# A change to a kernel

A Trainium2 kernel in Tile for eight cores. Each change is traced through the code before it is run; then its result is given, and at the end why.

## The inputs

From the reference program:

~~~python
D_MODEL = 1024
BATCH = 1
SEQ = 256
DEPTH = 1
CHUNK = 64
Q_BLOCK = 128
EPS = 1e-6
M_HEADS = 4
M_DK = 128
M_DV = 256
M_QK = M_HEADS * M_DK
M_V = M_HEADS * M_DV
CONV_W = 4
D_HEADS = 8
D_DH = 64
D_QK = D_HEADS * 2 * D_DH
D_V = D_HEADS * 2 * D_DH
X_HEADS = 4
X_DH = D_MODEL // X_HEADS
N_MEM = 256
N_EXPERTS = 32
TOP_K = 4
D_FF = D_MODEL
SWIGLU_LIMIT = 7.0
SWIGLU_ALPHA = 1.702
N_BRANCHES = 2
IN_SIZES = [M_QK, M_QK, M_V, M_V, 2 * M_HEADS, D_QK, D_QK, D_V, N_BRANCHES * D_MODEL]
N_IN = sum(IN_SIZES)
IN_SPLITS = np.cumsum(IN_SIZES[:-1]).tolist()
kernel_name = "hybrid_mlstm_diffattn_moe_stream_block"
_drawn_inputs = setup_float32
def setup_float32(seed: int = 0) -> dict:
    key = jax.random.key(0)
    ks = jax.random.split(key, 32)
    f32 = jnp.float32
    D, E, L = D_MODEL, N_EXPERTS, DEPTH
    def nrm(k, shape, scale):
        return jax.random.normal(k, shape, f32) * scale
    def gain(k, shape):
        return 1.0 + nrm(k, shape, 0.02)
    f_bias = jnp.broadcast_to(jnp.linspace(3.0, 6.0, M_HEADS, dtype=f32), (L, M_HEADS))
    b_if = jnp.concatenate([nrm(ks[3], (L, M_HEADS), 0.1), f_bias + nrm(ks[4], (L, M_HEADS), 0.1)], axis=-1)
    return {
        "x": nrm(ks[0], (BATCH, SEQ, D), 1.0),
        "mem": nrm(ks[1], (BATCH, N_MEM, D), 1.0),
        "norm_mix": gain(ks[2], (L, D)),
        "w_in": nrm(ks[5], (L, D, N_IN), D ** -0.5),
        "conv_w": nrm(ks[6], (L, CONV_W, 2 * M_QK), CONV_W ** -0.5),
        "b_if": b_if,
        "mlstm_gain": gain(ks[7], (L, M_HEADS, M_DV)),
        "diff_lambda": nrm(ks[8], (L, 4, D_DH), 0.1),
        "diff_gain": gain(ks[9], (L, 2 * D_DH)),
        "w_branch_m": nrm(ks[10], (L, M_V, D), M_V ** -0.5),
        "w_branch_d": nrm(ks[11], (L, D_V, D), D_V ** -0.5),
        "b_gate": nrm(ks[12], (L, N_BRANCHES * D), 0.1),
        "w_out": nrm(ks[13], (L, D, D), D ** -0.5),
        "norm_xattn": gain(ks[14], (L, D)),
        "norm_mem": gain(ks[15], (L, D)),
        "wq_x": nrm(ks[16], (L, D, D), D ** -0.5),
        "wkv_x": nrm(ks[17], (L, D, 2 * D), D ** -0.5),
        "wo_x": nrm(ks[18], (L, D, D), D ** -0.5),
        "norm_ffn": gain(ks[19], (L, D)),
        "w_router": nrm(ks[20], (L, D, E), D ** -0.5),
        "b_router": nrm(ks[21], (L, E), 0.01),
        "w_gu": nrm(ks[22], (L, E, D, 2 * D_FF), D ** -0.5),
        "b_gu": nrm(ks[23], (L, E, 2 * D_FF), 0.02),
        "w_dn": nrm(ks[24], (L, E, D_FF, D), D_FF ** -0.5),
        "b_dn": nrm(ks[25], (L, E, D), 0.02),
        "norm_final": gain(ks[26], (D,)),
    }
def setup_float32(seed=0):
    import zlib
    import numpy as np
    out = dict(_drawn_inputs(seed))
    spreads = {}
    factors = {'mlstm_gain': 2.921,
     'norm_xattn': 5.213,
     'norm_mem': 4.819,
     'b_router': 16.257,
     'b_gu': 21.649,
     'b_dn': 25.066,
     'norm_final': 7.897,
     'norm_ffn': 5.545}
    for name, (base, spread) in spreads.items():
        noise = np.random.default_rng([zlib.crc32(name.encode()), seed]).standard_normal(out[name].shape)
        drawn = base * np.exp(spread * noise) if base else spread * noise
        out[name] = __import__('jax').numpy.asarray(drawn.astype(out[name].dtype))
    for name, factor in factors.items():
        out[name] = (out[name] * factor).astype(out[name].dtype)
    return out
def setup_inputs():
    return {k: jnp.asarray(v).astype(jnp.bfloat16) for k, v in setup_float32(0).items()}
~~~

## The kernel

This version passes the check below. Parts that the changes do not touch are left out, as marked.

~~~python
import concourse.bass as bass
from concourse import mybir
AF = mybir.ActivationFunctionType
ALU = mybir.AluOpType
AX = mybir.AxisListType
F32 = mybir.dt.float32
BF = mybir.dt.bfloat16
HF = mybir.dt.float16
G = [list(range(8))]
EPS = 1e-6
CAP = 64
NEG = -1.0e30
MIDSZ = 56
EXPSZ = 138
AHEAD = 4
EARLYSZ = 74
GRP = ((0, 512), (512, 256), (768, 256))
def input_shard_spec():
    A = ("core_a", "core_b", "hbm")
    return {
        "w_gu": (None, A, None, None),
        "b_gu": (None, A, None),
        "w_dn": (None, A, None, None),
        "b_dn": (None, A, None),
        "w_branch_m": (None, None, A),
        "w_branch_d": (None, None, A),
        "w_out": (None, None, A),
        "wo_x": (None, None, A),
        "wq_x": (None, None, ("core_a", "core_b")),
        "w_router": (None, A, None),
    }
def kernel(tc, ins, outs):
    nc = tc.nc
    V, S, PE, GP = nc.vector, nc.scalar, nc.tensor, nc.gpsimd
    out = outs[0]
    def gather_all(dst, src, repeat=None, rearrange=None):
        kw = {"repeat": repeat} if repeat else {"rearrange": rearrange}
        if repeat == PMAJ:
            kw["sizes"] = {"k": 8}
        elif repeat == CMAJ:
            kw["sizes"] = {"c": 4}
        with tc.collective(replica_groups=G, shared_outs=[dst], sems=1) as cc:
            (recv,) = cc.sems
            inc = cc.remote_dma_broadcast_einops(dst, src, remote_sem=recv, **kw)
            cc.wait_inc(recv, inc, acquire=[dst])
    KMAJ = "R p f -> S p R f"
    CMAJ = "R (c r) f -> S r R c f"
    PMAJ = "R (q k) f -> S (R q) k f"
    with tc.sbuf_pool(name="const", bufs=1) as cp, tc.sbuf_pool(name="arena", bufs=1) as ar:
        def place(base, limit):
            pos = [base]
            def alloc(shape, dt, name):
                n = 1
                for s in shape[1:]:
                    n *= s
                n = (n * (4 if dt == F32 else 2) + 31) // 32 * 32
                t = ar.tile(shape, dt, name=name, offset=pos[0])
                pos[0] += n
                assert pos[0] <= limit, (name, pos[0], limit)
                return t
            return alloc, pos
        MID = MIDSZ * 1024
        TOP = MID + EXPSZ * 1024
        md, md_pos = place(0, MID)
        er, er_pos = place(TOP - EARLYSZ * 1024, TOP)
        w_in = ins["w_in"][0]
        xt = er([128, 2, 1024], BF, "xt")
        for j in range(2):
            nc.sync.dma_start(out=xt[:, j, :], in_=ins["x"][0, j * 128 : (j + 1) * 128, :])
        wif8 = er([128, 8, 8], BF, "wif8")
        rowsA = cp.tile([8, 128], BF, name="rowsA")
        nc.scalar.dma_start(out=rowsA[:], in_=ins["norm_mix"][0].rearrange("(k p) -> k p", p=128))
        bif8 = cp.tile([128, 8], BF, name="bif8")
        nc.scalar.dma_start(out=bif8[:], in_=ins["b_if"][0].partition_broadcast(128))
        nc.scalar.dma_start(out=wif8[:], in_=w_in[:, 3072:3080].rearrange("(k p) c -> p k c", p=128))
        mhalf = cp.tile([128, 2], F32, name="mhalf")
        GP.memset(mhalf[:], -0.5)
        warm = cp.tile([128, 2], F32, name="warm")
        S.activation(warm[:], mhalf[:], AF.Exp)
        pid = nc.sync.partition_id()
        pid_v = nc.vector.partition_id()
        h2 = pid // 2
        h2_v = pid_v // 2
        quad_v = pid_v // 4
        inq_v = nc.s_assert_within(pid_v - quad_v * 4, 0, 3, skip_runtime_bounds_check_because="pid mod 4")
        par_v = nc.s_assert_within(pid_v - h2_v * 2, 0, 1, skip_runtime_bounds_check_because="pid mod 2")
        def load_in(dst, off, n):
            nc.sync.dma_start(out=dst, in_=w_in[:, bass.ds(off, n)].rearrange("(k p) c -> p k c", p=128))
        w5 = [er([128, 8, 128], BF, f"w5_{g}") for g in range(3)]
        wqk = [er([128, 8, 128], BF, f"wqk_{g}") for g in range(2)]
        wvm = er([128, 8, 256], BF, "wvm")
        wom = er([128, 8, 128], BF, "wom")
        wgt = [er([128, 8, 128], BF, f"wgt_{g}") for g in range(2)]
        rowsB = cp.tile([20, 128], BF, name="rowsB")
        rowsD = cp.tile([8, 128], BF, name="rowsD")
        small = []
        def bcast(name, dram_row, n):
            t = cp.tile([128, n], BF, name=name)
            small.append((t[:], dram_row.partition_broadcast(128)))
            return t
        def one_small():
            if small:
                d, a = small.pop(0)
                nc.sync.dma_start(out=d, in_=a)
        for g in range(2):
            small.append((rowsD[4 * g : 4 * g + 4, :], ins["conv_w"][0][:, bass.ds(h2 * 128 + g * 512, 128)]))
        rowsG = cp.tile([1, 512], BF, name="rowsG")
        small.append((rowsG[:, 0:256], ins["diff_lambda"][0].flatten().unsqueeze(0)))
        small.append((rowsG[:, 256:384], ins["mlstm_gain"][0].flatten()[bass.ds(pid * 128, 128)].unsqueeze(0)))
        small.append((rowsG[:, 384:512], ins["diff_gain"][0:1, :]))
        small.append((rowsB[0:2, :], ins["b_gate"][0].rearrange("(g d) -> g d", g=2)[:, bass.ds(pid * 128, 128)]))
        small.append((rowsB[2:3, :], ins["norm_ffn"][0:1, bass.ds(pid * 128, 128)]))
        small.append((rowsB[3:4, :], ins["norm_xattn"][0:1, bass.ds(pid * 128, 128)]))
        small.append((rowsB[4:12, :], ins["norm_mem"][0].rearrange("(k p) -> k p", p=128)))
        small.append((rowsB[12:20, :], ins["norm_ffn"][0].rearrange("(k p) -> k p", p=128)))
        wr = cp.tile([128, 32], BF, name="wr")
        small.append((wr[:], ins["w_router"][0]))
        brb = bcast("brb", ins["b_router"][0], 32)
        rowsC = cp.tile([64, 128], BF, name="rowsC")
        small.append((rowsC[:], ins["b_gu"][0].rearrange("e (k p) -> (e k) p", p=128)))
        bdn = cp.tile([4, 1024], BF, name="bdn")
        small.append((bdn[:], ins["b_dn"][0]))
        rowsF = cp.tile([4, 256], BF, name="rowsF")
        small.append((rowsF[:], ins["norm_final"].rearrange("(c n) -> c n", c=4)))
        load_in(w5[0][:], pid * 128 + 3080, 128)
        load_in(w5[1][:], pid * 128 + 4104, 128)
        one_small()
        load_in(wqk[0][:], h2 * 128, 128)
        one_small()
        load_in(wqk[1][:], h2 * 128 + 512, 128)
        one_small()
# ... lines 132 to 145 left out
        def load_w(name, dram, n, pm=True):
            t = md([128, 8, n], BF, name)
            nc.sync.dma_start(out=t[:], in_=dram.rearrange("(p k) c -> p k c" if pm else "(k p) c -> p k c", p=128))
            one_small()
            return t
# ... lines 151 to 167 left out
                    pos = 0
                    wraps += 1
                ring.append((e, kind, k, pos, 2 if wraps else (1 if pos + sz > (EXPSZ - EARLYSZ) * 1024 else 0)))
                pos += sz
        sent = []
        def send(dst, src):
            if len(sent) % 2 == 0:
                one_small()
            d = nc.sync.dma_start(out=dst, in_=src)
            if len(sent) >= AHEAD:
                tc.add_manual_dep(d.ins, sent[-AHEAD].ins.name, mybir.DependencyInfo(mybir.DependencyClass.Sync, mybir.DependencyReason.DATA), reason="bounded DMA queue")
            sent.append(d)
        def stream(n):
            while ring and n:
                e, kind, k, o, _ = ring.pop(0)
                n -= 1
                if kind == 0:
                    t = ar.tile([128, 2048], BF, name=f"gu{e}_{k}", offset=MID + o)
                    for hf in range(2):
                        send(t[64 * hf : 64 * hf + 64, :], ins["w_gu"][0, e, k * 128 + 64 * hf : k * 128 + 64 * hf + 64, :])
                    gu_t[e][k] = t
                elif e == 3:
                    g = (0, 0, 0, 0, 1, 1, 2, 2)[k]
                    a, c0, n = 1024 // GRP[g][1], GRP[g][0], GRP[g][1]
                    r0 = 128 * a * (k if g == 0 else k % 2)
                    t = ar.tile([128, a, n], BF, name=f"dn{e}_{k}", offset=MID + o)
                    send(t[:], ins["w_dn"][0, e, r0 : r0 + 128 * a, c0 : c0 + n].rearrange("(a p) n -> p a n", p=128))
                    dn_t[e][k] = t
                else:
                    t = ar.tile([128, 1024], BF, name=f"dn{e}_{k}", offset=MID + o)
                    send(t[:], ins["w_dn"][0, e, k * 128 : (k + 1) * 128, :])
                    dn_t[e][k] = t
        stream(sum(1 for r in ring if r[4] == 0))
        sc = cp
        ident = cp.tile([128, 128], BF, name="ident")
        GP.memset(ident[:], 1.0)
        GP.affine_select(out=ident[:], in_=ident[:], compare_op=ALU.is_equal, fill=0.0, base=0, pattern=[[-1, 128]], channel_multiplier=1)
        ident32 = er([128, 128], F32, "ident32")
        GP.tensor_copy(ident32[:], ident[:])
        ones_f = cp.tile([128, 128], F32, name="ones_f")
        GP.memset(ones_f[:], 1.0)
        tri1 = er([128, 128], F32, "tri1")
        GP.affine_select(out=tri1[:], in_=ones_f[:], compare_op=ALU.is_ge, fill=0.0, base=0, pattern=[[1, 128]], channel_multiplier=-1)
        ones_b = cp.tile([128, 128], BF, name="ones_b")
        GP.memset(ones_b[:], 1.0)
        nones_r = er([1, 128], F32, "nones_r")
        GP.memset(nones_r[:], -1.0)
        zrow = er([1, 256], F32, "zrow")
        GP.memset(zrow[:], 0.0)
        tri = er([128, 128], F32, "tri")
        GP.memset(tri[:], 0.0)
        GP.affine_select(out=tri[:], in_=tri[:], compare_op=ALU.is_ge, fill=NEG, base=0, pattern=[[1, 128]], channel_multiplier=-1)
        def rsqrt(dst, src, n):
            V.tensor_scalar(out=dst, in0=src, scalar1=n * EPS, scalar2=None, op0=ALU.add)
            e = mhalf[0 : dst.shape[0], 0 : dst.shape[1]]
            GP.tensor_tensor(out=dst, in0=dst, in1=e, op=ALU.pow)
        def sig1(out_, t, num):
            V.scalar_tensor_tensor(out=out_, in0=t, scalar=1.0, in1=num, op0=ALU.add, op1=ALU.mult)
        with tc.psum_pool(name="ps1", bufs=1) as pp:
            def psum(shape, dt=F32, tag="p", bufs=2):
                return pp.tile(shape, dt, name=tag, tag=tag, bufs=bufs)
            def cols(rows, n, name):
                p = psum([128, n], BF, "tp", 1)
                PE.transpose(p[:], rows[:], ident[0:n, 0:n])
                t = cp.tile([128, n], F32, name=name)
                V.tensor_copy(t[:], p[:])
                return t
            junk = er([128, 1024], BF, "junk")
            junk2 = er([128, 1024], BF, "junk2")
            def norm_stats(src, nm):
                ss = sc.tile([128, 2], F32, name=nm + "_ss")
                V.scalar_tensor_tensor(out=junk2[:], in0=src[:, 0, :], scalar=1.0, in1=src[:, 0, :], op0=ALU.mult, op1=ALU.mult, accum_out=ss[:, 0:1])
                S.activation(junk[:], src[:, 1, :], AF.Square, accum_out=ss[:, 1:2])
                return ss
            def norm_rs(ss, nm):
                rs = sc.tile([128, 2], F32, name=nm + "_rs")
                rsqrt(rs[:], ss[:], 1024)
                return rs
            def norm_diag(rs, nm):
                dg = er([128, 2, 128], HF, nm + "_dg")
                for j in range(2):
                    V.tensor_scalar(out=dg[:, j, :], in0=identh[:], scalar1=rs[:, j : j + 1], scalar2=32.0, op0=ALU.mult, op1=ALU.mult)
                return dg
            def norm_T(src, dg, nm):
                T = er([128, 8, 256], HF, nm + "_T")
                pts = []
                for k2 in range(4):
                    pt = psum([128, 2, 256], F32, *(("nt", 2), ("att0", 1), ("nt", 2), ("att1", 1))[k2])
                    for kk in range(2):
                        k = 2 * k2 + kk
                        for j in range(2):
                            PE.matmul(pt[:, kk, j * 128 : (j + 1) * 128], lhsT=src[:, j, k * 128 : (k + 1) * 128], rhs=dg[:, j, :], start=True, stop=True)
                    pts.append(pt)
                return T, pts
            def norm_T_out(T, pts, gain, which):
                for k2 in which:
                    pt = pts[k2]
                    if k2 % 2 == 0:
                        V.tensor_tensor(out=T[:, 2 * k2 : 2 * k2 + 2, :], in0=pt[:], in1=gain[:, 2 * k2 : 2 * k2 + 2].unsqueeze(2).to_broadcast([128, 2, 256]), op=ALU.mult)
                    else:
                        for kk in range(2):
                            k = 2 * k2 + kk
                            S.activation(T[:, k, :], pt[:, kk, :], AF.Copy, scale=gain[:, k : k + 1])
            def proj_T(w, src_T, tag="pj"):
                p = psum([128, 256], F32, tag)
                for k in range(8):
                    PE.matmul(p[:], lhsT=w[:, k, :], rhs=src_T[:, k, :], start=(k == 0), stop=(k == 7))
                return p
            wrm = er([128, 512], BF, "wrm")
            V.memset(wrm[:], 0.0)
            def keep_warm(n, tag="tp", bufs=1):
                p = psum([128, 512], F32, tag, bufs)
                for _ in range(n):
                    PE.matmul(p[:], lhsT=wrm[:, 0:128], rhs=wrm[:], start=True, stop=True)
            stage1 = tc.manual_schedule(engines={mybir.EngineType.PE, mybir.EngineType.Activation, mybir.EngineType.DVE})
            stage1.__enter__()
            identh = cp.tile([128, 128], HF, name="identh")
# ... lines 285 to 292 left out
            bif32 = sc.tile([128, 2], F32, name="bif32")
# ... lines 294 to 303 left out
            gif = sc.tile([128, 2, 2], F32, name="gif")
            V.tensor_tensor(out=gif[:], in0=pif[:], in1=bif32[:].unsqueeze(1).to_broadcast([128, 2, 2]), op=ALU.add)
            fa = sc.tile([128, 2], F32, name="fa")
            V.scalar_tensor_tensor(out=fa[:], in0=gif[:, :, 1], scalar=-1.0, in1=gif[:, :, 1], op0=ALU.mult, op1=ALU.max)
            S.activation(fa[:], fa[:], AF.Exp, scale=-1.0)
            S.activation(fa[:], fa[:], AF.Ln, bias=1.0)
            lf = sc.tile([128, 2], F32, name="lf")
            qd = er([128, 256], HF, "qd")
# ... lines 312 to 318 left out
            for i in range(8):
                GP.tensor_scalar(out=cdg[:, i, :], in0=ident[:], scalar1=colD[:, i : i + 1], scalar2=None, op0=ALU.mult)
            V.scalar_tensor_tensor(out=lf[:], in0=gif[:, :, 1], scalar=0.0, in1=fa[:], op0=ALU.min, op1=ALU.subtract)
            zqk = er([128, 2, 260], HF, "zqk")
            GP.memset(zqk[:, :, 0:3], 0.0)
            p = proj_T(wqk[0], hT)
            S.copy(zqk[:, 0, 3:259], p[:])
            pB = psum([128, 2], F32, "sc", 1)
            PE.matmul(pB[:], lhsT=tri1[:], rhs=lf[:], start=True, stop=False)
            PE.matmul(pB[:, 1:2], lhsT=ones_f[:], rhs=lf[:, 0:1], start=False, stop=True)
            Bcol = sc.tile([128, 2], F32, name="Bcol")
            acol = sc.tile([128, 2], F32, name="acol")
# ... lines 331 to 339 left out
            def scores(j):
# ... lines 341 to 346 left out
                mx = sc.tile([128, 2], F32, name=f"dmx{j}")
# ... lines 348 to 352 left out
            def expo(j, ps_, mx):
                kv = 128 * (j + 1)
                ee = er([128, 2, 256], HF, f"dee{j}")
                sm = sc.tile([128, 2], F32, name=f"dsm{j}")
                for c in range(2):
                    S.activation(ee[:, c, 0:kv], ps_[c][:, 0:kv], AF.Exp, bias=mx[:, c : c + 1], scale=0.125, accum_out=sm[:, c : c + 1])
                return ee, sm
            sc1 = scores(1)
# ... lines 361 to 370 left out
            for j in range(2):
                PE.matmul(pm[:, 256 + j : 257 + j], lhsT=Mr[:, j * 128 : (j + 1) * 128], rhs=ones_f[0:1, 0:1], start=True, stop=True)
            ecol = sc.tile([128, 2], F32, name="ecol")
            V.tensor_tensor(out=ecol[:], in0=Bcol[:], in1=pm[:, 256:258], op=ALU.add)
            arg = er([128, 2, 128], F32, "darg")
            V.tensor_tensor(out=arg[:], in0=pm[:, 0:256].rearrange("p (a b) -> p a b", a=2), in1=tri[:].unsqueeze(1).to_broadcast([128, 2, 128]), op=ALU.add)
            sc0 = scores(0)
            Dm = er([128, 3, 128], F32, "Dm")
            S.activation(ecol[:], ecol[:], AF.Exp, scale=-1.0)
            S.activation(Dm[:, 0, :], arg[:, 0, :], AF.Exp, bias=acol[:, 0:1])
            S.activation(Dm[:, 1, :], pm[:, 128:256], AF.Exp, bias=acol[:, 0:1])
            S.activation(Dm[:, 2, :], arg[:, 1, :], AF.Exp, bias=acol[:, 1:2])
            e0 = expo(0, *sc0)
            dsc = [e0, e1]
            for g in range(2):
                th = er([128, 256], F32, f"cth{g}")
                S.activation(th[:], pcs[g][:], AF.Tanh, scale=0.5)
                o = er([128, 256], HF, f"qk{g}")
                sig1(o[:], th[:], pcs[g][:])
# ... lines 390 to 392 left out
            vext = er([128, 2, 257], HF, "vext")
            GP.memset(vext[:, :, 256:257], 1.0)
            go = er([128, 2, 128], F32, "go")
            vd = er([128, 2, 128], HF, "vd")
            pgn = psum([128, 512], F32, "tp", 1)
            PE.matmul(pgn[:], lhsT=ones_b[0:1, :], rhs=rowsG[:], start=True, stop=True)
            gains = sc.tile([128, 512], BF, name="gains")
            S.copy(gains[:], pgn[:])
            dl, mgain, dgain = gains[:, 0:256], gains[:, 256:384], gains[:, 384:512]
            mgh = sc.tile([128, 128], F32, name="mgh")
            GP.tensor_scalar(out=mgh[:], in0=mgain, scalar1=0.5, scalar2=None, op0=ALU.mult)
            lp = sc.tile([128, 2, 64], F32, name="lp")
            dl4 = dl.rearrange("p (a b c) -> p a b c", a=2, b=2)
            GP.tensor_tensor(out=lp[:], in0=dl4[:, :, 0, :], in1=dl4[:, :, 1, :], op=ALU.mult)
            dg8 = sc.tile([128, 128], F32, name="dg8")
            GP.tensor_scalar(out=dg8[:], in0=dgain, scalar1=0.8 * 128 ** 0.5, scalar2=None, op0=ALU.mult)
            pvs = []
            for j in range(2):
# ... lines 411 to 420 left out
            ls = sc.tile([128, 2], F32, name="ls")
            V.tensor_reduce(out=ls[:], in_=lp[:], axis=AX.X, op=ALU.add)
            S.activation(ls[:], ls[:], AF.Exp)
            Pm = er([128, 384], HF, "Pm")
            V.scalar_tensor_tensor(out=Pm[:], in0=pst[:], scalar=0.25 * 128 ** -0.5, in1=Dm[:].rearrange("p a b -> p (a b)"), op0=ALU.mult, op1=ALU.mult)
# ... lines 426 to 428 left out
            for j in range(2):
                S.activation(go[:, j, :], pvs[j][:, 384:512], AF.Tanh, scale=0.5)
                GP.tensor_tensor(out=go[:, j, :], in0=go[:, j, :], in1=mgh[:], op=ALU.mult)
                GP.tensor_tensor(out=go[:, j, :], in0=go[:, j, :], in1=mgh[:], op=ALU.add)
            nlam = sc.tile([128, 1], F32, name="nlam")
            V.tensor_scalar(out=nlam[:], in0=ls[:, 1:2], scalar1=ls[:, 0:1], scalar2=-0.2, op0=ALU.subtract, op1=ALU.add)
            paT = psum([128, 3, 128], HF, "tp", 1)
            aT = er([128, 3, 128], HF, "aT")
            for j in (1, 0):
# ... lines 438 to 443 left out
                aa = er([128, 256], HF, f"daa{j}")
                V.scalar_tensor_tensor(out=aa[:, 0:kv], in0=ee[:, 0, 0:kv], scalar=sm[:, 0:1], in1=t1[:, 0:kv], op0=ALU.mult, op1=ALU.add)
                for kk in range(j + 1):
                    b = 0 if j == 0 else 1 + kk
# ... lines 448 to 453 left out
            rd = sc.tile([128, 2, 4], F32, name="rd")
            s2 = sc.tile([128, 2, 2], F32, name="s2")
# ... lines 456 to 471 left out
            for j in range(2):
                S.activation(junkm[:], pns[j][:, 0:256], AF.Square, scale=rd[:, j, 0:1], accum_out=rd[:, j, 1:2])
            rsqrt(rd[:, :, 2], rd[:, :, 1], 256)
            for j in range(2):
                S.activation(junkm[:, 0:128], po[:, j, :], AF.Square, accum_out=s2[:, j, 0:1])
            rsqrt(s2[:, :, 1], s2[:, :, 0], 128)
            colB = cols(rowsB, 20, "colB")
            mT, mps = norm_T(mt, mdg, "m")
# ... lines 480 to 499 left out
            hbg = sc.tile([128, 2], F32, name="hbg")
            V.tensor_scalar(out=hbg[:], in0=colB[:, 0:2], scalar1=0.5, scalar2=None, op0=ALU.mult)
            tg = md([128, 2, 256], F32, "tg")
            for g in range(2):
                p = proj_T(wgt[g], hT)
                S.activation(tg[:, g, :], p[:], AF.Tanh, bias=hbg[:, g : g + 1], scale=0.5)
            pxo = psum([128, 2, 128], BF, "tp", 1)
            for j in range(2):
# ... lines 508 to 534 left out
            x1 = md([128, 256], F32, "x1")
            V.scalar_tensor_tensor(out=x1[:], in0=p[:], scalar=0.5, in1=xTo[:], op0=ALU.mult, op1=ALU.add)
            mine3 = md([128, 256], HF, "mine3")
            ag3 = md([128, 8, 256], HF, "ag3")
            ss3 = sc.tile([1, 256], F32, name="ss3")
            ag3s = sc.tile([8, 256], F32, name="ag3s")
# ... lines 541 to 557 left out
            gfo = sc.tile([128, 1], F32, name="gfo")
            V.tensor_scalar(out=gfo[:], in0=colB[:, 2:3], scalar1=32.0, scalar2=None, op0=ALU.mult)
            wrg = sc.tile([128, 32], F32, name="wrg")
# ... lines 561 to 564 left out
            rx = sc.tile([128, 2], F32, name="rx")
            prx = psum([128, 2], F32, "sc", 1)
            qx = m2([128, 2, 256], HF, "qx")
            for d in range(2):
# ... lines 569 to 571 left out
                if d == 0:
                    for j in range(2):
                        PE.matmul(prx[:, j : j + 1], lhsT=ag3s[:, j * 128 : (j + 1) * 128], rhs=ones_f[0:8, 0:1], start=True, stop=True)
                    rsqrt(rx[:], prx[:], 1024)
                    V.tensor_scalar(out=rx[:], in0=rx[:], scalar1=2.0, scalar2=None, op0=ALU.mult)
                if d == 0:
# ... lines 578 to 584 left out
            xmx = sc.tile([128, 2], F32, name="xmx")
            px = m2([128, 2, 256], HF, "px")
            xsm = sc.tile([128, 2], F32, name="xsm")
            for j in range(2):
                V.tensor_reduce(out=xmx[:, j : j + 1], in_=psx[j][:], axis=AX.X, op=ALU.max)
                V.scalar_tensor_tensor(out=xmx[:, j : j + 1], in0=xmx[:, j : j + 1], scalar=-1.0, in1=rx[:, j : j + 1], op0=ALU.mult, op1=ALU.mult)
                S.activation(px[:, j, :], psx[j][:], AF.Exp, bias=xmx[:, j : j + 1], scale=rx[:, j : j + 1], accum_out=xsm[:, j : j + 1])
            V.reciprocal(xsm[:], xsm[:])
            ptx = psum([128, 2, 256], HF, "tp", 1)
# ... lines 594 to 629 left out
            with tc.collective(replica_groups=G, shared_outs=[ag5l[:], ag5[:]], sems=2) as cc:
# ... lines 631 to 635 left out
                rs2 = sc.tile([128, 2], F32, name="rs2")
                agl = ag5l[:].rearrange("p r (j n) -> p j n r", j=2)
                V.tensor_reduce(out=rs2[:].unsqueeze(2), in_=agl[:, :, 32:33, :], axis=AX.X, op=ALU.add)
                rsqrt(rs2[:], rs2[:], 1024)
                cc.wait_inc(cc.sems[1], inc1, acquire=[ag5[:]])
            keep_warm(24)
            stage1.__exit__(None, None, None)
            ustr = cp.tile([128, 128], BF, name="ustr")
            GP.affine_select(out=ustr[:], in_=ones_b[:], compare_op=ALU.is_gt, fill=0.0, base=0, pattern=[[1, 128]], channel_multiplier=-1)
            iota = cp.tile([128, CAP], F32, name="iota")
            GP.iota(iota[:], pattern=[[1, CAP]], base=-256, channel_multiplier=0, allow_small_or_imprecise_dtypes=True)
            rsel = cp.tile([128, 2, 32], BF, name="rsel")
            rtmp = cp.tile([128, 128], mybir.dt.int32, name="rtmp")
            GP.iota(rtmp[:], pattern=[[-1, 128]], base=128, channel_multiplier=1)
            GP.memset(rsel[:], 0.0)
            rt2 = cp.tile([128, 128], mybir.dt.int32, name="rt2")
            V.tensor_scalar(out=rt2[:, 0:16], in0=rtmp[:, 0:16], scalar1=15, scalar2=None, op0=ALU.bitwise_and)
# ... lines 653 to 655 left out
            qsel = cp.tile([128, 128], F32, name="qsel")
            V.tensor_scalar(out=qsel[:], in0=rt2[:], scalar1=0.0, scalar2=None, op0=ALU.is_equal)
        MOELIM = md_pos[0] - 8 * 256 * 2 - 8 * 66 * 4
        mo, mo_pos = place(0, MOELIM)
        with tc.psum_pool(name="ps2", bufs=1) as pp:
            def psum(shape, dt=F32, tag="p", bufs=2):
                return pp.tile(shape, dt, name=tag, tag=tag, bufs=bufs)
            a2 = [mo([128, 2, g[1]], BF, f"a2{i}") for i, g in enumerate(GRP)]
            lsum = mo([128, 2, 33], F32, "lsum")
            V.tensor_reduce(out=lsum[:, :, 0:32], in_=agl[:, :, 0:32, :], axis=AX.X, op=ALU.add)
            lg = mo([128, 2, 32], F32, "lg")
            v8 = sc.tile([128, 2, 8], F32, name="v8")
            for j in range(2):
                V.scalar_tensor_tensor(out=lg[:, j, :], in0=lsum[:, j, 0:32], scalar=rs2[:, j : j + 1], in1=brb[:], op0=ALU.mult, op1=ALU.add)
                V.max(out=v8[:, j, :], in_=lg[:, j, :])
            lo = sc.tile([128, 2, 4], F32, name="lo")
            V.tensor_copy(lo[:], lg[:, :, bass.ds(pid_v * 4, 4)])
            mk = sc.tile([128, 2, 4], BF, name="mk")
# ... lines 674 to 678 left out
            posm = sc.tile([128, 8], F32, name="posm")
            V.scalar_tensor_tensor(out=posm[:], in0=mk[:].rearrange("p a b -> p (a b)"), scalar=-256.0, in1=ppos[:].rearrange("p a b -> p (a b)"), op0=ALU.mult, op1=ALU.add)
            Ps = mo([128, 8, CAP], HF, "Ps")
            V.tensor_tensor(out=Ps[:], in0=iota[:].unsqueeze(1).to_broadcast([128, 8, CAP]), in1=posm[:].unsqueeze(2).to_broadcast([128, 8, CAP]), op=ALU.is_equal)
# ... lines 683 to 686 left out
            nv0 = sc.tile([128, 2], F32, name="nv0")
            V.tensor_scalar(out=nv0[:].unsqueeze(2), in0=v8[:, :, 0:1], scalar1=-1.0, scalar2=None, op0=ALU.mult)
            e4 = sc.tile([128, 2, 8], F32, name="e4")
            s4 = sc.tile([128, 2], F32, name="s4")
            cb = sc.tile([128, 2, 4], F32, name="cb")
            tgT = mo([128, 8, 4 * CAP], HF, "tgT")
            for k2 in range(4):
# ... lines 694 to 697 left out
                for kk in range(2):
# ... lines 699 to 701 left out
                    else:
                        S.activation(tgT[:, k, :], pg[:, kk, :], AF.Copy, scale=gfff[:, k : k + 1])
            for j in range(2):
                S.activation(e4[:, j, 0:4], v8[:, j, 0:4], AF.Exp, bias=nv0[:, j : j + 1], accum_out=s4[:, j : j + 1])
                S.activation(e4[:, j, 4:8], lo[:, j, :], AF.Exp, bias=nv0[:, j : j + 1])
            V.reciprocal(s4[:], s4[:])
            for j in range(2):
                V.scalar_tensor_tensor(out=cb[:, j, :], in0=e4[:, j, 4:8], scalar=s4[:, j : j + 1], in1=mk[:, j, :], op0=ALU.mult, op1=ALU.mult)
            cbb = sc.tile([128, 2, 4], HF, name="cbb")
            V.tensor_copy(cbb[:], cb[:])
            Pw = mo([128, 8, 2, CAP], HF, "Pw")
            for o in range(2):
                GP.tensor_tensor(out=Pw[:, :, o, :], in0=Ps[:], in1=cbb[:].rearrange("p a b -> p (a b)").unsqueeze(2).to_broadcast([128, 8, CAP]), op=ALU.mult)
            pwT = mo([128, 4, 2, 128], HF, "pwT")
            ysb = [mo([128, 512], BF, f"ysb{a}") for a in range(3)]
# ... lines 717 to 722 left out
            cnt = sc.tile([1, 1], mybir.dt.int32, name="cnt")
            cntf = sc.tile([1, 1], F32, name="cntf")
# ... lines 725 to 729 left out
            def gate_up(e):
                pgt = [psum([128, 8, CAP], F32, "b", 4) for _ in range(2)]
                for h in range(2):
                    o = e * 16 + h * 8
                    PE.matmul(pgt[h][:], lhsT=rowsC[:], rhs=ident[0:64, o : o + 8].unsqueeze(2).to_broadcast([64, 8, CAP]), start=True, stop=False, skip_group_check=True)
                for k in range(8):
                    for f in range(16):
                        PE.matmul(pgt[f // 8][:, f % 8, :], lhsT=gu_t[e][k][:, f * 128 : (f + 1) * 128], rhs=tgT[:, k, e * CAP : (e + 1) * CAP], start=False, stop=(k == 7), skip_group_check=True)
                return pgt
            def swiglu(e, pgt, parts):
                gt, up, sg, act = gts[e % 2], ups[e % 2], sgs[e % 2], acs[e % 2]
                n = 8 // parts
                for i in range(parts):
                    f = slice(i * n, i * n + n)
                    V.tensor_scalar(out=gt[:, f], in0=pgt[0][:, f], scalar1=7.0, scalar2=None, op0=ALU.min)
                    S.activation(sg[:, f], gt[:, f], AF.Tanh, scale=0.851)
                    V.tensor_scalar(out=up[:, f], in0=pgt[1][:, f], scalar1=7.0, scalar2=-7.0, op0=ALU.min, op1=ALU.max)
                    V.scalar_tensor_tensor(out=up[:, f], in0=up[:, f], scalar=1.0, in1=gt[:, f], op0=ALU.add, op1=ALU.mult)
                    sig1(act[:, f], sg[:, f], up[:, f])
            selB = sc.tile([4, 4, CAP], BF, name="selB")
            GP.tensor_scalar(out=selB[:], in0=ident[0:4, 0:4].unsqueeze(2).to_broadcast([4, 4, CAP]), scalar1=2.0, scalar2=None, op0=ALU.mult)
            def down(e, each=None):
                py = psum([128, 512], F32, "y", 2)
                for hf in range(2):
                    PE.matmul(py[64 * hf : 64 * hf + 64, :], lhsT=selB[:, e, :], rhs=bdn[:, hf * 512 : (hf + 1) * 512], start=True, stop=False, skip_group_check=True)
                for k in range(8):
                    for hf in range(2):
                        PE.matmul(py[64 * hf : 64 * hf + 64, :], lhsT=acs[e % 2][:, k, :], rhs=dn_t[e][k][:, hf * 512 : (hf + 1) * 512], start=False, stop=(k == 7), skip_group_check=True)
                    if each:
                        each(k)
                S.activation(ysb[e][:], py[:], AF.Copy, scale=0.5)
            def scatter_prep():
                for e2 in range(2):
                    ptw = psum([128, 2, 256], HF, "y", 2)
                    for e in range(2):
                        for j in range(2):
                            PE.transpose(ptw[:, e, j * 128 : (j + 1) * 128], Pw[:, j * 4 + 2 * e2 + e].rearrange("p a b -> p (a b)"), identh[:])
                    for e in range(2):
                        V.tensor_copy(pwT[:, 2 * e2 + e].rearrange("p J (s q) -> p s J q", s=8), ptw[:, e].rearrange("p (s J q) -> p s J q", s=8, J=2))
            sel32 = sc.tile([128, 32], HF, name="sel32")
            x2own = mo([128, 8, 128], HF, "x2own")
            gfin = sc.tile([128, 256], BF, name="gfin")
            selF = sc.tile([4, 128], BF, name="selF")
            GP.tensor_copy(selF[:].rearrange("p (a b) -> p a b", a=4), ident[0:4, 0:4].unsqueeze(2).to_broadcast([4, 4, 32]))
            def own_rows():
                pgf = psum([128, 256], F32, "y", 2)
                PE.matmul(pgf[:], lhsT=selF[:], rhs=rowsF[:], start=True, stop=True)
                S.copy(gfin[:], pgf[:])
                V.tensor_copy(sel32[:], identh[:, bass.ds(inq_v * 32, 32)])
                V.tensor_copy(x2own[:], ag5[:, :, bass.ds(quad_v * 128, 128)])
            pas = [[None, None], [None, None]]
            def partial_init(J, tag, bufs):
                for hf in range(2):
                    pas[J][hf] = psum([128, 512], F32, tag, bufs)
            def scatter(e):
                for hf in range(2):
                    for J in range(2):
                        h = slice(64 * hf, 64 * hf + 64)
                        PE.matmul(pas[J][hf][:], lhsT=pwT[h, e, J, :], rhs=ysb[e][h, :], start=(e == 0), stop=(e == 3), skip_group_check=True)
# ... lines 789 to 802 left out
            posl = sc.tile([128, 2, 4], F32, name="posl")
            pose = sc.tile([128, 2], F32, name="pose")
            cbe = sc.tile([128, 2], F32, name="cbe")
            sele = sc.tile([64, 16], BF, name="sele")
            selBe = sc.tile([4, CAP], BF, name="selBe")
# ... lines 808 to 814 left out
            def more_tokens(e):
# ... lines 816 to 818 left out
                V.tensor_copy(sele[:], ident[0:64, bass.ds(e * 16, 16)])
                for j in range(2):
                    V.tensor_scalar(out=Pse[:, j, :], in0=iota[:], scalar1=pose[:, j : j + 1], scalar2=None, op0=ALU.is_equal)
                    V.tensor_scalar(out=Pge[:, j, :], in0=Pse[:, j, :], scalar1=rs2[:, j : j + 1], scalar2=32.0, op0=ALU.mult, op1=ALU.mult)
                    for o in range(2):
                        V.tensor_scalar(out=Pwe[:, j, o, :], in0=Pse[:, j, :], scalar1=cbe[:, j : j + 1], scalar2=None, op0=ALU.mult)
                pgt = [psum([128, 8, CAP], F32, "b", 4) for _ in range(2)]
                for k in range(8):
                    for j in range(2):
                        PE.matmul(pgt[0][:, k, :], lhsT=ag5[:, k, j * 128 : (j + 1) * 128], rhs=Pge[:, j, :], start=(k == 0 and j == 0), stop=(j == 1), skip_group_check=True)
                V.tensor_tensor(out=tgTe[:], in0=pgt[0][:], in1=gfff.unsqueeze(2).to_broadcast([128, 8, CAP]), op=ALU.mult)
                py = psum([128, 512], F32, "y", 2)
                ptw = psum([128, 256], HF, "y", 2)
                for j in range(2):
                    PE.transpose(ptw[:, j * 128 : (j + 1) * 128], Pwe[:, j].rearrange("p a b -> p (a b)"), identh[:])
                V.tensor_copy(pwTe[:].rearrange("p J (s q) -> p s J q", s=8), ptw[:].rearrange("p (s J q) -> p s J q", s=8, J=2))
                for h in range(2):
                    PE.matmul(pgt[h][:], lhsT=rowsC[:], rhs=sele[:, h * 8 : h * 8 + 8].unsqueeze(2).to_broadcast([64, 8, CAP]), start=True, stop=False, skip_group_check=True)
                with tc.For_i(0, 8, 1) as k:
                    nc.gpsimd.dma_start(out=wte[:], in_=ins["w_gu"][0, bass.ds(e, 1), bass.ds(k * 128, 128), :].rearrange("a p n -> p (a n)"))
                    V.tensor_copy(tke[:].unsqueeze(1), tgTe[:, bass.ds(k, 1), :])
                    for f in range(16):
                        PE.matmul(pgt[f // 8][:, f % 8, :], lhsT=wte[:, f * 128 : (f + 1) * 128], rhs=tke[:], start=False, stop=False, skip_group_check=True)
                swiglu(1, pgt, 1)
                for hf in range(2):
                    PE.matmul(py[64 * hf : 64 * hf + 64, :], lhsT=selBe[:], rhs=bdn[:, hf * 512 : (hf + 1) * 512], start=True, stop=False, skip_group_check=True)
                with tc.For_i(0, 8, 1) as k:
                    nc.gpsimd.dma_start(out=wte[:, 0:1024], in_=ins["w_dn"][0, bass.ds(e, 1), bass.ds(k * 128, 128), :].rearrange("a p n -> p (a n)"))
                    V.tensor_copy(tke[:].unsqueeze(1), acs[1][:, bass.ds(k, 1), :])
                    for hf in range(2):
                        PE.matmul(py[64 * hf : 64 * hf + 64, :], lhsT=tke[:], rhs=wte[:, hf * 512 : (hf + 1) * 512], start=False, stop=False, skip_group_check=True)
                S.activation(ysb[0][:], py[:], AF.Copy, scale=0.5)
                for hf in range(2):
                    h = slice(64 * hf, 64 * hf + 64)
                    for J in range(2):
                        PE.matmul(pas[J][hf][:], lhsT=pwTe[h, J, :], rhs=ysb[0][h, :], start=False, stop=False, skip_group_check=True)
            ALL = (mybir.EngineType.PE, mybir.EngineType.Activation, mybir.EngineType.DVE, mybir.EngineType.Pool, mybir.EngineType.SP)
            many = nc.values_load(cnt[0:1, 0:1], engines=ALL, min_val=0, max_val=256, skip_runtime_bounds_check_because="a count of 256 tokens")
            with tc.If(many > CAP):
                V.tensor_copy(posl[:].rearrange("p a b -> p (a b)"), posm[:])
                with tc.For_i(0, 3, 1):
                    V.tensor_scalar(out=posl[:], in0=posl[:], scalar1=-float(CAP), scalar2=None, op0=ALU.add)
                    with tc.For_i(0, 4, 1) as e:
                        more_tokens(e)
            stage2 = tc.manual_schedule(engines={mybir.EngineType.PE, mybir.EngineType.Activation, mybir.EngineType.DVE})
            stage2.__enter__()
            p3 = gate_up(3)
            own_rows()
            pf = psum([128, 256], F32, "y", 2)
            for c in range(4):
                o = pf[32 * c : 32 * c + 32, :]
                PE.matmul(o.rearrange("p (a b) -> p a b", a=2), lhsT=sel32[:], rhs=x2own[:, 2 * c : 2 * c + 2, :], start=True, stop=False, tile_position=(0, 32 * c), skip_group_check=True)
            swiglu(3, p3, 2)
            with tc.collective(replica_groups=G, shared_outs=[t[:] for t in a2], sems=3) as cc:
                incs = []
                pys = [psum([128, 512], F32, t, b) for t, b in (("b", 4), ("b", 4), ("y", 2))]
                def down_part(g, ks):
                    n = GRP[g][1]
                    a = 1024 // n
                    if ks[0] == 0:
                        PE.matmul(pys[g][0:64, 0:n], lhsT=selB[:, 3, :], rhs=bdn[:, GRP[g][0] : GRP[g][0] + n], start=True, stop=False, skip_group_check=True)
                    for k in ks:
                        h = slice(64 * (k % 2), 64 * (k % 2) + 64)
                        PE.matmul(pys[g][h, 0:n], lhsT=acs[1][:, k, :], rhs=dn_t[3][(0, 4, 6)[g] + k // a][:, k % a, :], start=(k == 1), stop=(k >= 6), skip_group_check=True)
                    if ks[-1] == 7:
                        S.activation(ysl[g][:], pys[g][:, 0:n], AF.Copy, scale=0.5)
                def scatter_part(g):
                    c0, n = GRP[g]
                    hf, cl = c0 // 512, slice(c0 % 512, c0 % 512 + n)
                    for J in range(2):
                        PE.matmul(pas[J][hf][:, cl], lhsT=pwT[:, 3, J, :], rhs=ysl[g][:], start=False, stop=True, skip_group_check=True)
                    V.tensor_copy(pout[g][:, 0, :], pas[0][hf][:, cl])
                    S.copy(pout[g][:, 1, :], pas[1][hf][:, cl])
                    incs.append(cc.remote_dma_broadcast_einops(a2[g][:], pout[g][:], remote_sem=cc.sems[g], rearrange="R (S q) j f -> S (R q) j f"))
                def fill(n, g):
                    for _ in range(n):
                        PE.matmul(pys[g][:, 0:256], lhsT=ident[:], rhs=gains[:, 0:256], start=True, stop=True, skip_group_check=True)
                down(2, lambda k: fill(1, 1) if k > 3 else None)
                down_part(0, range(2))
                fill(1, 1)
                down_part(0, range(2, 4))
                scatter(2)
                down_part(0, range(4, 6))
                fill(1, 1)
                down_part(0, range(6, 8))
                fill(1, 1)
                down_part(1, range(4))
                scatter_part(0)
                down_part(1, range(4, 8))
                down_part(2, range(4))
                scatter_part(1)
                down_part(2, range(4, 8))
                fill(3, 0)
                scatter_part(2)
                fill(4, 0)
                for g, (c0, n) in enumerate(GRP):
                    cc.wait_inc(cc.sems[g], incs[g], acquire=[a2[g][:]])
                    for c in range(c0 // 256, (c0 + n) // 256):
                        for j in range(2):
                            PE.matmul(pf[32 * c : 32 * c + 32, :], lhsT=rsel[:, j, :], rhs=a2[g][:, j, 256 * c - c0 : 256 * c - c0 + 256], start=False, stop=(j == 1), tile_position=(0, 32 * c), skip_group_check=True)
            stage2.__exit__(None, None, None)
            fs = sc.tile([128, 2], F32, name="fs")
            junkf = mo([128, 256], BF, "junkf")
            S.activation(junkf[:], pf[:], AF.Square, accum_out=fs[:, 0:1])
            t6 = mo([128, 256], F32, "t6")
            V.scalar_tensor_tensor(out=t6[:], in0=pf[:], scalar=32.0, in1=gfin[:], op0=ALU.mult, op1=ALU.mult)
            pq = psum([128, 1], F32, "pa", 2)
            PE.matmul(pq[:], lhsT=qsel[:], rhs=fs[:, 0:1], start=True, stop=True)
            rsqrt(fs[:, 1:2], pq[:], 1024)
            mine6 = [mo([128, 256], BF, f"mine6{i}") for i in range(2)]
            ag6 = [ar.tile([32, 8, 256], BF, name=f"ag6{i}", offset=MID + 4096 * i) for i in range(4)]
            with tc.collective(replica_groups=G, shared_outs=[t[:] for t in ag6], sems=4) as cc:
                incs = []
                for c in range(4):
                    if c == 0:
                        V.tensor_scalar(out=mine6[0][0:64, :], in0=t6[0:64, :], scalar1=fs[0:64, 1:2], scalar2=None, op0=ALU.mult)
                    elif c == 2:
                        S.activation(mine6[1][64:128, :], t6[64:128, :], AF.Copy, scale=fs[64:128, 1:2])
                    incs.append(cc.remote_dma_broadcast_einops(ag6[c][:], mine6[c // 2][32 * c : 32 * c + 32, :], remote_sem=cc.sems[c], repeat="R r f -> S r R f"))
                for c in range(4):
                    cc.wait_inc(cc.sems[c], incs[c], acquire=[ag6[c][:]])
            for c in range(4):
                (nc.sync, nc.scalar)[c % 2].dma_start(
                    out=out[0, :, 256 * c : 256 * c + 256].rearrange("(s r) d -> r s d", s=8),
                    in_=ag6[c][:],
                )
~~~

## The check

Each version is built for the chip and then run in the instruction-level simulator with its race detector on. The run must end, and the outputs must be finite and agree with the reference within bounds. A version can fail by a data race, a semaphore race, a deadlock, NaN or inf, wrong values, a read of memory that it has not written, or a refusal by the build. The simulator fills memory that was never written with NaN and refuses most reads of bytes that still belong to an earlier tile. Tile gives a tile its slot at its first write; tiles of one tag take their slots in the order in which the code first writes them, while other ready work may be reordered; a deadlock over slots is found when the kernel is built. The race detector takes semaphore waits and drains, with what follows from them, as order. Queue order serves between TensorE's matmuls and transposes, except in the row-tile case below; on another engine it does not order a compute instruction's write after an earlier compute instruction's read, whatever the distance. It also counts as data races, when nothing orders them, two engines on one PSUM bank and 32-partition quadrant, reads included; two matmuls from different row tiles of one tiling mode into one bank and quadrant; and two Pool instructions in which different Q7 cores both read or both write the same 16 partitions, the cores being counted from each operand's start partition. A wait on an engine's compute instruction covers its earlier compute instructions. Most reads of SBUF or PSUM bytes last written under another tensor's name are refused, padding included.

## Change 1, to the kernel above

~~~diff
--- before.py
+++ after.py
@@ -218,9 +218,7 @@
         GP.memset(tri[:], 0.0)
         GP.affine_select(out=tri[:], in_=tri[:], compare_op=ALU.is_ge, fill=NEG, base=0, pattern=[[1, 128]], channel_multiplier=-1)
         def rsqrt(dst, src, n):
-            V.tensor_scalar(out=dst, in0=src, scalar1=n * EPS, scalar2=None, op0=ALU.add)
-            e = mhalf[0 : dst.shape[0], 0 : dst.shape[1]]
-            GP.tensor_tensor(out=dst, in0=dst, in1=e, op=ALU.pow)
+            GP.tensor_scalar(out=dst, in0=src, scalar1=n * EPS, scalar2=-0.5, op0=ALU.add, op1=ALU.pow)
         def sig1(out_, t, num):
             V.scalar_tensor_tensor(out=out_, in0=t, scalar=1.0, in1=num, op0=ALU.add, op1=ALU.mult)
         with tc.psum_pool(name="ps1", bufs=1) as pp:
~~~

### Trace

1. The diff has one hunk, inside `rsqrt(dst, src, n)`.
   - Removed: `V.tensor_scalar(out=dst, in0=src, scalar1=n * EPS, scalar2=None, op0=ALU.add)`, a VectorE read of `src` and write of `dst`.
   - Removed: the slice `e = mhalf[...]` and `GP.tensor_tensor(out=dst, in0=dst, in1=e, op=ALU.pow)`, a Pool read and write of `dst`.
   - Added: `GP.tensor_scalar(out=dst, in0=src, scalar1=n * EPS, scalar2=-0.5, op0=ALU.add, op1=ALU.pow)`, a Pool read of `src` and write of `dst`.
   - No pool tag, semaphore, shape or offset is altered. `rsqrt` is a helper, so each of its call sites is altered.

2. Arithmetic. The old pair gives (src + n·EPS) ** (-0.5), the exponent coming from `GP.memset(mhalf[:], -0.5)`. The new line applies `op0` add with `scalar1`, then `op1` pow with `scalar2=-0.5`, in the same order. For n = 1024 the addend is 1.024e-3 in both forms. Sums of squares are nonnegative, so the base is positive. The value matches.

3. `mhalf` after the change. It keeps one printed reader, `S.activation(warm[:], mhalf[:], AF.Exp)`, and its memset stands before that. No printed read is left without a writer.

4. Operand memory, call by call. The new instruction hands `src` straight to the Pool engine, whereas formerly VectorE read it. Where does each `src` live?
   - `norm_rs`: `rsqrt(rs[:], ss[:], 1024)`, with `ss = sc.tile(...)` and `sc = cp`, the SBUF pool "const". SBUF, so legal on that count.
   - `rsqrt(rd[:, :, 2], rd[:, :, 1], 256)`: `rd = sc.tile([128, 2, 4], F32, name="rd")`, SBUF. Input and output are different columns of one tile, each a stride of 4 elements over two entries, with equal shapes [128, 2].
   - `rsqrt(s2[:, :, 1], s2[:, :, 0], 128)`: `s2` is from `sc`, SBUF, shapes [128, 2].
   - `rsqrt(rx[:], prx[:], 1024)`: `prx = psum([128, 2], F32, "sc", 1)`. The helper `psum` returns `pp.tile(...)` from `tc.psum_pool(name="ps1", bufs=1)`. This source is in PSUM.
   - `rsqrt(rs2[:], rs2[:], 1024)`: `rs2` is from `sc`, SBUF, in place.
   - `rsqrt(fs[:, 1:2], pq[:], 1024)`: `pq = psum([128, 1], F32, "pa", 2)` from the pool "ps2". This source is in PSUM too.
   Other call sites could stand on omitted lines; they are not needed here.

5. Does Pool have any route to `prx`? The matmuls `PE.matmul(prx[:, j : j + 1], lhsT=ag3s[...], rhs=ones_f[0:8, 0:1], ...)` for j = 0 and 1 put columns 0 and 1 into that PSUM tile. In the old form VectorE took them out to `rx` in SBUF, and Pool then touched only `rx` and `mhalf`, both SBUF. That evacuation was the removed first line. In the new form the Pool instruction's `in0` is `prx[:]` itself.
   The Trainium skill's page "PSUM — Partial Sum Buffer" states that GpSimd cannot touch PSUM at all, having no read or write port to it, and that a GpSimd instruction with a PSUM operand fails the back end's verifier. The call names `GP` explicitly, so the engine choice that Tile makes for engine-agnostic operations does not apply. The enclosing `if d == 0:` is a Python branch taken on the first trip of `for d in range(2)`, so the instruction is always emitted.

6. The second PSUM site repeats this: `PE.matmul(pq[:], lhsT=qsel[:], rhs=fs[:, 0:1], ...)` writes `pq`, then Pool would read it directly. It lies outside any runtime condition and is emitted in every build.

7. Order at the SBUF sites. The removed VectorE instruction waited on the producers of `src`: for `ss`, VectorE's `accum_out=ss[:, 0:1]` and ScalarE's `accum_out=ss[:, 1:2]`. Tile records the new Pool read of `ss` as a dependency on both and generates the semaphores. Readers of `rs`, such as `norm_diag`, followed a Pool write before and still do. The `manual_schedule` engines are PE, Activation and DVE; Pool is not among them before or after. No unordered pair shows in the printed lines at these sites.

8. Q7 cores. Input and output at each SBUF site start at partition 0 and span 128 partitions, so core k reads and writes the same 16 partitions for both operands. No cross-core pair arises.

9. Weighing. The arithmetic is equal and the SBUF sites keep their order and shapes. The two sites with `prx[:]` and `pq[:]` place a PSUM operand on a Pool instruction, which the hardware rules forbid whatever the schedule. This is met while the kernel is built, ahead of any race, NaN or numeric comparison. The forecast is a refusal by the build, first at `rsqrt(rx[:], prx[:], 1024)`.

Verdict before the run: the build refuses it (chance of passing: 3 in 100).

### Result

The version was refused by the build.

~~~text
AssertionError: tensor_scalar on nc.gpsimd: op0=add and op1=pow must each be one of bypass, add, subtract, mult, max, min, is_equal, is_gt, is_ge, is_le, is_lt, the Pool engine's TENSOR_SCALAR op set (neuron-cc: NCC_IXCG966 "Instruction engine check failed (Pool)"; a bit-vector op pair is a Vector-engine-only form there, NCC_IBIR766). not_equal and the bit-vector ops run on nc.vector.tensor_scalar; divide, pow, mod and abs_max on neither engine's tensor_scalar
~~~

## Trying a fix

The message refuses op0=add with op1=pow in tensor_scalar on nc.gpsimd: add is in the Pool set, pow is not, and VectorE's tensor_scalar has no pow either. The added line in rsqrt asks for that pair; the removed pow was a GP.tensor_tensor with the exponent -0.5 in mhalf. Which call site raised the message is not shown. A repair can keep the addition on Pool, as the change wants, and give pow back its tensor_tensor form. Reordering the two ops cannot help. A second fault, found in steps 5 and 6, would remain: prx and pq lie in PSUM, which Pool cannot read. Each has to be copied by VectorE into rx or fs[:, 1:2] first. Copying at these two places leaves the SBUF call sites wholly on Pool.

~~~diff
--- before.py
+++ after.py
@@ -219,5 +219,7 @@
         GP.affine_select(out=tri[:], in_=tri[:], compare_op=ALU.is_ge, fill=NEG, base=0, pattern=[[1, 128]], channel_multiplier=-1)
         def rsqrt(dst, src, n):
-            GP.tensor_scalar(out=dst, in0=src, scalar1=n * EPS, scalar2=-0.5, op0=ALU.add, op1=ALU.pow)
+            GP.tensor_scalar(out=dst, in0=src, scalar1=n * EPS, scalar2=None, op0=ALU.add)
+            e = mhalf[0 : dst.shape[0], 0 : dst.shape[1]]
+            GP.tensor_tensor(out=dst, in0=dst, in1=e, op=ALU.pow)
         def sig1(out_, t, num):
             V.scalar_tensor_tensor(out=out_, in0=t, scalar=1.0, in1=num, op0=ALU.add, op1=ALU.mult)
@@ -571,5 +573,6 @@
                     for j in range(2):
                         PE.matmul(prx[:, j : j + 1], lhsT=ag3s[:, j * 128 : (j + 1) * 128], rhs=ones_f[0:8, 0:1], start=True, stop=True)
-                    rsqrt(rx[:], prx[:], 1024)
+                    V.tensor_copy(rx[:], prx[:])
+                    rsqrt(rx[:], rx[:], 1024)
                     V.tensor_scalar(out=rx[:], in0=rx[:], scalar1=2.0, scalar2=None, op0=ALU.mult)
                 if d == 0:
@@ -923,5 +926,6 @@
             pq = psum([128, 1], F32, "pa", 2)
             PE.matmul(pq[:], lhsT=qsel[:], rhs=fs[:, 0:1], start=True, stop=True)
-            rsqrt(fs[:, 1:2], pq[:], 1024)
+            V.tensor_copy(fs[:, 1:2], pq[:])
+            rsqrt(fs[:, 1:2], fs[:, 1:2], 1024)
             mine6 = [mo([128, 256], BF, f"mine6{i}") for i in range(2)]
             ag6 = [ar.tile([32, 8, 256], BF, name=f"ag6{i}", offset=MID + 4096 * i) for i in range(4)]
~~~

Pool's tensor_scalar now carries add alone, and pow runs in the form that passed before. Both PSUM sources are read by VectorE at the places where it read them earlier, so the manual order and the release of their slots are unchanged. The two Pool instructions work on equal partitions from partition 0, and Tile orders them through dst. No tile is added. The remaining risk is a call of rsqrt on a left-out line with a PSUM source; the printed calls likely cover every norm. Chance of passing: 92 in 100.

The patched version passed the check.

The run confirms that the patched version passes the check; it was not run on a chip. The patch cures the refusal for the check and keeps the addition on Pool, but gives up the single instruction: the SBUF sites take two instructions, as before the change, and the two PSUM sites take three. The two `V.tensor_copy` hunks rest on the PSUM rule, as no run tested them alone. The try is too strict in saying that each source has to be copied by VectorE: a VectorE add straight from PSUM, as before the change, would also do. That the printed calls cover every norm is a guess at left-out lines.

## Why change 1 failed

The rule that decides comes from the message: Pool's `tensor_scalar` takes a fixed set of ops, whatever memory its operands lie in. Before the change, each op stood in a form that its engine accepts, and the VectorE instruction also took the two PSUM sources out to SBUF. The second rule, that Pool cannot read PSUM, is the PSUM page's; no run reached it.

On a chip. The build refuses this version, so no program exists and nothing reaches a chip.

The trace in hindsight. The forecast of a refusal was right, but its stated cause is not the one that the message reports: the trace decided on PSUM operands in steps 4 to 6 and again in step 9. Step 2 checked the arithmetic of `op1` and not whether Pool's `tensor_scalar` accepts it. Step 9 is false in "first at `rsqrt(rx[:], prx[:], 1024)`": the op check holds at any call, and the calls on `rd` and `s2` stand earlier in the code. Step 4's "SBUF, so legal on that count" limits itself to memory and stands. The fault at `prx` and `pq` is real by the PSUM page, and in the patched version Pool reads neither. The first result says nothing on steps 7 and 8.

To carry over. When separate instructions are fused into one Pool `tensor_scalar`, check each op against that instruction's op set on that engine, since `pow` in `tensor_tensor` does not carry over, and check the memory of every caller's operand.
